# A change to a kernel

A Trainium2 kernel in Tile. Each change is traced through the code before it is run; then its result is given, and at the end why.

## The inputs

From the reference program:

~~~python
D_MODEL = 1024
BATCH = 1
SEQ = 128
DEPTH = 4
DEC_BATCH = 1
DEC_SEQ = 512
PAST_LEN = 128
GRID_W = 64
N_MIXERS = 4
N_DA = (DEPTH + 3) // 4
N_NA = (DEPTH + 2) // 4
N_GQ = (DEPTH + 1) // 4
N_HY = DEPTH // 4
Q_BLOCK = 128
D_FF = 4 * D_MODEL
DA_DH = 64
DA_HEADS = D_MODEL // (2 * DA_DH)
NA_DH = 64
NA_HEADS = D_MODEL // NA_DH
NA_WIN_ROWS = 8
NA_WIN_COLS = 16
GQ_DH = 64
GQ_HEADS = D_MODEL // GQ_DH
GQ_KV_HEADS = 4
GQ_GROUP = GQ_HEADS // GQ_KV_HEADS
HY_ORDER = 2
HY_SHORT = 3
HY_BANDS = 16
HY_EMB = 1 + 2 * HY_BANDS
HY_FFN = 64
HY_DECAY_MIN = 3.07
HY_DECAY_MAX = 15.35
ROPE_BASE = 10000.0
LN_EPS = 1e-5
RMS_EPS = 1e-6
DN_ALPHA = (2 * DEPTH) ** 0.25
DN_BETA = (8 * DEPTH) ** -0.25
NEG_INF = -1e30
kernel_name = "hybrid_diffusion_trunk_step"
_first_inputs = setup_inputs
_narrow_inputs = setup_inputs
~~~

The reference program's inputs, by name, type and shape:

~~~text
x_prompt: float32 [1, 128, 1024]
x_sample: float32 [1, 512, 1024]
c: float32 [1, 1024]
cache_da_k: float32 [1, 1, 128, 8, 128]
cache_da_v: float32 [1, 1, 128, 8, 128]
cache_na_k: float32 [1, 1, 128, 16, 64]
cache_na_v: float32 [1, 1, 128, 16, 64]
cache_gq_k: float32 [1, 1, 128, 4, 64]
cache_gq_v: float32 [1, 1, 128, 4, 64]
c_ctx: float32 [1024]
ada_w: float32 [4, 1024, 6144]
ada_b: float32 [4, 6144]
ln_g: float32 [4, 2, 1024]
ln_b: float32 [4, 2, 1024]
mlp_w1: float32 [4, 1024, 4096]
mlp_w2: float32 [4, 4096, 1024]
da_w_qkv: float32 [1, 1024, 3072]
da_w_o: float32 [1, 1024, 1024]
da_lambda: float32 [1, 4, 64]
da_subln_g: float32 [1, 128]
na_w_qkv: float32 [1, 1024, 3072]
na_w_o: float32 [1, 1024, 1024]
na_rel_bias: float32 [1, 16, 15, 31]
gq_w_qkv: float32 [1, 1024, 1536]
gq_w_o: float32 [1, 1024, 1024]
gq_q_norm: float32 [1, 64]
gq_k_norm: float32 [1, 64]
hy_w_in: float32 [1, 1024, 3072]
hy_short_w: float32 [1, 3, 3072]
hy_short_b: float32 [1, 3072]
hy_ffn_w1: float32 [1, 33, 64]
hy_ffn_b1: float32 [1, 64]
hy_ffn_w2: float32 [1, 64, 64]
hy_ffn_b2: float32 [1, 64]
hy_ffn_freq: float32 [1, 64]
hy_ffn_w3: float32 [1, 64, 4096]
hy_log_decay: float32 [1, 4096]
hy_filter_bias: float32 [1, 2, 1024]
hy_w_o: float32 [1, 1024, 1024]
~~~

## The kernel

This version passes the check below. Parts that the changes do not touch are left out, as marked.

~~~python
import math
from contextlib import ExitStack
import numpy as np
import concourse.bass as bass
import concourse.tile as tile
from concourse import mybir
from concourse._compat import with_exitstack
F32 = mybir.dt.float32
F32R = mybir.dt.float32r
AF = mybir.ActivationFunctionType
ALU = mybir.AluOpType
AX = mybir.AxisListType
PSUM = bass.MemoryType.PSUM
P = 128
D = 1024
KD = D // P
CTX = 128
LAT = 512
TOK = CTX + LAT
NT = TOK // P
HALF = TOK // 2
DFF = 4096
GRID_W = 64
ROWS = LAT // GRID_W
# ... lines 25 to 31 left out
LSZ = KD * TOK
MODS = (0, 1, 3, 4)
GATES = (2, 5)
def lat_order():
    i = np.arange(LAT)
    return (i % ROWS) * GRID_W + i // ROWS
def lat_inverse():
    t = np.arange(LAT)
    return (t % GRID_W) * ROWS + t // GRID_W
def pair_dims():
    lo = np.concatenate([np.arange(0, 16), np.arange(32, 48)])
# ... lines 43 to 49 stand in the diff
    return pair_cols(2 * j * 64, (2 * j + 1) * 64)
def gq_heads(j):
    return (j, j + 4) if j < 4 else (j + 4, j + 8)
def gq_cols(j):
    a, b = gq_heads(j)
    return pair_cols(a * 64, b * 64)
def rope_angles():
    t = lat_order()
    inv = 10000.0 ** (-np.arange(16, dtype=np.float32) / np.float32(16))
# ... lines 59 to 61 left out
    return np.concatenate([row, col], 0).astype(np.float32)
def shape_constants():
# ... lines 64 to 66 left out
    cos32 = np.cos(ang.astype(np.float64)).astype(np.float32)
    sin32 = np.sin(ang.astype(np.float64)).astype(np.float32)
    cosr = np.ones((P, TOK), np.float32)
# ... lines 70 to 78 stand in the diff
    masks = []
    for b, lo in ((0, 0), (1, -8), (3, -16)):
        kc = lo + np.arange(2 * P) // ROWS
        qg, kg = 16 * b + qc, 16 * b + kc
        cs = np.clip(qg - 8, 0, GRID_W - 16)
        inside = (kg[None, :] >= cs[:, None]) & (kg[None, :] < cs[:, None] + 16)
        masks.append(np.where(inside, 0.0, NEG).astype(np.float32))
# ... lines 86 to 88 left out
    w = math.pi * (2 * np.arange(P) + 1) / (2 * CTX)
    arg = np.arange(CTX)[:, None] * w[None, :]
    c["hyfwdc"] = np.stack([np.cos(arg), np.sin(arg)], 1).astype(np.float32)
    c["hyinvc"] = np.stack([np.cos(arg.T) / CTX, np.sin(arg.T) / CTX], 1).astype(np.float32)
    emb = np.zeros((P, TOK), np.float32)
# ... lines 94 to 109 left out
def hy_times():
    e, cp, r = np.meshgrid(np.arange(2), np.arange(GRID_W // 2), np.arange(ROWS), indexing="ij")
# ... lines 112 to 126 left out
def prepare(inp):
# ... lines 128 to 130 left out
    x = np.concatenate([g["x_prompt"][0], g["x_sample"][0][o]], 0)
    d["x_tok"] = x.reshape(NT, P, D).transpose(1, 0, 2)
    d["x_t"] = x.T.reshape(KD, P, TOK).transpose(1, 0, 2)
    d["cvec"] = np.stack([g["c_ctx"], g["c"][0]], -1).reshape(KD, P, 2).transpose(1, 0, 2)
    d["ada_w"] = g["ada_w"]
    d["ada_b"] = g["ada_b"]
    d["ln_t"] = np.stack([g["ln_g"], g["ln_b"]], 2).reshape(DEPTH, 2, 2, KD, P).transpose(4, 0, 1, 2, 3)
    d["ln_g"] = g["ln_g"]
    d["ln_b"] = g["ln_b"]
    d["w1"] = np.stack([np.stack([unit_a(g["mlp_w1"][l], np.arange(f * P, f * P + P)) for f in range(32)]) for l in range(DEPTH)])
    d["w2"] = np.stack([np.stack([unit_b(g["mlp_w2"][l], 4 * ch, q * 256) for ch in range(8) for q in range(4)]) for l in range(DEPTH)])
    for nm, wq, cf in (("da", g["da_w_qkv"][0], da_cols), ("na", g["na_w_qkv"][0], na_cols)):
        d[nm + "_qk"] = np.stack([unit_a(wq, s * D + cf(j)) for j in range(8) for s in range(2)])
        d[nm + "_v"] = np.stack([unit_b(wq, 4 * kh, 2 * D + 256 * gr) for gr in range(4) for kh in range(2)])
    wq = g["gq_w_qkv"][0]
# ... lines 146 to 152 stand in the diff
    ck = g["cache_na_k"][0, 0].reshape(P, D)
    d["na_ck"] = np.stack([ck[:, na_cols(j)].T for j in range(8)])
    ck = g["cache_gq_k"][0, 0].reshape(P, 256)
    d["gq_ck"] = np.stack([ck[:, pair_cols(128 * i, 128 * i + 64)].T for i in range(2)])
    for nm in ("da", "na", "gq"):
        d[nm + "_cv"] = g[f"cache_{nm}_v"].reshape(P, -1)
    d["da_lam"] = g["da_lambda"].reshape(1, 256)
    d["da_sub"] = g["da_subln_g"].reshape(P, 1)
    kc = np.arange(3 * P) // ROWS - 16
    rk = np.arange(3 * P) % ROWS
    qc, rq = np.arange(P) // ROWS, np.arange(P) % ROWS
    rr = rk[None, :] - rq[:, None] + 7
# ... lines 165 to 171 stand in the diff
    d["hy_w2"] = g["hy_ffn_w2"][0]
    d["hy_b"] = np.stack([g["hy_ffn_b1"][0], g["hy_ffn_b2"][0], g["hy_ffn_freq"][0]], 1)
    d["hy_w3"] = g["hy_ffn_w3"][0]
# ... lines 175 to 177 left out
OUT_SHAPES = {
    "y": (TOK, D),
# ... lines 180 to 183 left out
def finish(r):
    y = r["y"]
    out = [y[:CTX][None], y[CTX:][lat_inverse()][None]]
    for nm, cf, n in (("da", da_cols, 8), ("na", na_cols, 8), ("gq", lambda i: pair_cols(128 * i, 128 * i + 64), 2)):
# ... lines 188 to 194 left out
class Trunk:
    HL = 5
    RAW = 3
    NS = 16
    def __init__(self, ctx, tc, a, outs, layers):
        self.ctx, self.tc, self.nc, self.a, self.o, self.layers = ctx, tc, tc.nc, a, outs, layers
        e = ctx.enter_context
        self.base = e(tc.tile_pool(name="base", bufs=1))
        self.psum = e(tc.tile_pool(name="psum", bufs=1, space=PSUM))
        self.dram = e(tc.tile_pool(name="dram", bufs=1, space=bass.MemoryType.DRAM))
        self.wlist = self.weight_order()
        self.wi = 0
        self.wraw, self.whl = {}, {}
        self.w_dma = 0
        self.w_cv = 0
        self.pending = self.after = None
        self.relieve = False
        self.extra = []
        self.tn = 0
    def L(self, dt, name):
        return self.base.tile([P, LSZ], dt, tag="L", bufs=5, name=name)
    def S(self, dt, name, n=640):
        self.tn += 1
        return self.base.tile([P, n], dt, tag="S", bufs=self.NS, name=f"{name}{self.tn}")
    def small(self, n, name):
        self.tn += 1
        return self.base.tile([P, n], F32, tag="small", bufs=12, name=f"{name}{self.tn}")
    def scratch(self, n, name, bufs=2):
        self.tn += 1
        return self.scr.tile([P, n], F32, tag=name, bufs=bufs, name=f"{name}{self.tn}")
    def b1(self, shape, name):
        self.tn += 1
        return self.psum.tile(shape, F32, tag="b1", bufs=4, name=f"{name}{self.tn}")
    def b2(self, shape, name):
        self.tn += 1
        return self.psum.tile(shape, F32, tag="b2", bufs=2, name=f"{name}{self.tn}")
# ... lines 231 to 266 left out
            t = self.base.tile([P, 2, 1024], F32R, tag="hl", bufs=self.HL, name=f"hl{i}")
# ... lines 268 to 280 left out
        mm = self.nc.tensor.matmul
        mm(ps, w[0], x[0], start=start, stop=False)
        mm(ps, w[0], x[1], start=False, stop=False)
        mm(ps, w[1], x[0], start=False, stop=stop)
# ... lines 285 to 299 left out
        self.hmask = b.tile([P, 2], F32, name="hmask")
# ... lines 301 to 326 left out
        bufs = [self.ada_load(l, i) for i in range(ahead)]
        ps = None
# ... lines 329 to 385 left out
        ln, base = (l, 2) if j == 0 else (l + 1, 0)
# ... lines 387 to 394 left out
        self.hl = self.L(F32R, f"hl_{self.tn}").rearrange("p (k t) -> p k t", k=KD)
# ... lines 396 to 398 left out
        st = self.small(12, "st").rearrange("p (a b) -> p a b", a=2)
# ... lines 400 to 407 left out
        nc.scalar.activation(r, r, AF.Identity, bias=rs[:, 1:2], scale=rs[:, 0:1])
# ... lines 409 to 412 left out
        pss = [self.b1([P, 4, P], "lnt") for _ in range(2)]
# ... lines 414 to 446 left out
        p, self.after = self.after, None
# ... lines 448 to 473 left out
        self.after = self.ln_residual
# ... lines 475 to 566 left out
        for _ in ada:
# ... lines 568 to 573 left out
    def v_gen(self, nm, gr, vv, chunks, state):
        nc = self.nc
        us = [self.wget((nm + "_v", 2 * gr + kh)) for kh in range(2)]
        for t in range(NT):
            if t == 3 and self.pending:
                self.flush()
            ps = self.b1([P, 256], "v")
            c = slice(t * P, (t + 1) * P)
            for k in range(KD):
                u, kk = us[k // 4], k % 4
                f = slice(kk * 256, (kk + 1) * 256)
                self.mm3(ps, (self.hh[:, k, c], self.hl[:, k, c]), (u[:, 0, f], u[:, 1, f]), k == 0, k == KD - 1)
                if k == 3:
                    yield 1310
            nc.scalar.copy(vv[:, chunks[t], :], ps)
# ... lines 589 to 621 stand in the diff
    def softmax_stats(self, ps, m):
        self.nc.vector.tensor_reduce(m, ps, axis=AX.XY, op=ALU.max, negate=True)
    def transposed(self, pr, n):
        nc = self.nc
        pt = self.S(F32, "pt", n * P)
        done = 0
        while done < n:
            c = min(3, n - done)
            ps = self.b1([P, 3 * P], "ptp")
            for i in range(c):
                nc.tensor.transpose(ps[:, i * P:(i + 1) * P], pr[:, (done + i) * P:(done + i + 1) * P], self.ident)
            dst = pt[:, done * P:(done + c) * P]
            if c == 3:
                nc.scalar.copy(dst, ps[:, :c * P])
            else:
                nc.vector.tensor_copy(dst, ps[:, :c * P])
            done += c
        return pt
    def run_units(self, units):
        gen, st = {}, {}
        n = len(units)
        feed = lambda: None
        for s in range(n + 3):
            opening = None
            if s < n:
                unit, opening, feed = units[s]
                gen[s] = unit.scores()
                if not opening:
                    next(gen[s])
            if 0 <= s - 1 < n:
                st[s - 1] = next(gen.pop(s - 1))
            if 0 <= s - 2 < n:
                st[s - 2] = units[s - 2][0].transpose(st[s - 2])
            if 0 <= s - 3 < n:
                units[s - 3][0].values(st.pop(s - 3))
            if opening:
                opening()
                feed()
                next(gen[s])
            if s < n:
# ... lines 662 to 686 stand in the diff
        da = l == 0
# ... lines 688 to 713 stand in the diff
                if j % 2 == 0:
                    v = vv[:, gr % 2]
                    nc.sync.dma_start(v[:, cch, :], a[nm + "_cv"][:, gr * 256:(gr + 1) * 256])
                    yield from self.v_gen(nm, gr, v, chunks, nm + "_vs")
# ... lines 718 to 771 stand in the diff
                    stream.append((u, (lambda j=j: opening(j)) if n == 0 else None, feed))
            self.run_units(stream)
            if da:
# ... lines 775 to 781 stand in the diff
        nc.sync.dma_start(t.rearrange("p a b -> p (a b)"), self.a["da_lam"].to_broadcast([P, 256]))
        out = scr.tile([P, 1], F32, name="neglam")
        s = scr.tile([P, 2], F32, name="lams")
        def compute():
# ... lines 786 to 788 left out
            nc.vector.tensor_reduce(s, pr, axis=AX.X, op=ALU.add)
            nc.scalar.activation(s, s, AF.Exp)
# ... lines 791 to 801 stand in the diff
            add(bm[:, 0:256], st[:, 128:384], msk[:, 0])
            eng.memset(bm[:, 256:384], 0.0)
        elif i == 1:
            add(bm[:, 0:192], st[:, 64:256], msk[:, 1, 0:192])
            eng.memset(bm[:, 192:320], 0.0)
            add(bm[:, 320:384], st[:, 256:320], msk[:, 1, 192:256])
        elif i == 2:
            add(bm[:, 0:64], st[:, 64:128], msk[:, 1, 0:64])
            eng.memset(bm[:, 64:192], 0.0)
            add(bm[:, 192:384], st[:, 128:320], msk[:, 1, 64:256])
        else:
            eng.memset(bm[:, 0:128], 0.0)
            add(bm[:, 128:384], st[:, 0:256], msk[:, 2])
        return bm
    def mixer_gq(self, l):
# ... lines 817 to 823 stand in the diff
            gg = scr.tile([P, 4], F32, name="gqg")
            nc.sync.dma_start(gg, a["gq_g"])
            cs = [self.S(F32, "rope") for _ in range(2)]
            for s in range(2):
                nc.sync.dma_start(cs[s], a["rope"][:, s])
            nc.sync.dma_start(vx[:, 5, :], a["gq_cv"])
            for _ in self.v_gen("gq", 0, vx, (0, 1, 2, 3, 4), "gq_vs"):
                pass
            qa = self.L(F32, "qall").rearrange("p (k t) -> p k t", k=KD)
            tab = {}
            for i in range(2):
                t = [self.S(F32, f"tab{i}{s}") for s in range(2)]
# ... lines 836 to 842 stand in the diff
                ps = self.b2([P, 2, 512], "ss")
                for h in range(2):
                    nc.tensor.matmul(ps[:, h, :HALF], hon, sq[:, h * HALF:(h + 1) * HALF], start=True, stop=True)
                rs = sq
# ... lines 847 to 857 stand in the diff
                    return
                nc.vector.tensor_mul(x, x, rs)
                nc.sync.dma_start(self.o["gq_ks"][i], x[:, 0:CTX])
                kcs[i] = scr.tile([P, P], F32, name=f"kc{i}")
# ... lines 862 to 875 stand in the diff
                if len(late) > 1:
# ... lines 877 to 896 stand in the diff
            both = self.L(F32R, f"dft{self.tn}")
            hi, lo = both[:, 0:LSZ // 2], both[:, LSZ // 2:LSZ]
        else:
            hi, lo = self.L(F32R, f"dfth{self.tn}"), self.L(F32R, f"dftl{self.tn}")
        out, at = {}, 0
        for nm in names:
            src = self.a[nm]
            n = int(np.prod(src.shape[1:]))
            flat = src.rearrange("p a b c -> p (a b c)") if len(src.shape) == 4 else (
                src.rearrange("p a b -> p (a b)") if len(src.shape) == 3 else src.rearrange("p a b c d -> p (a b c d)"))
# ... lines 907 to 914 left out
    def sine(self, x):
# ... lines 916 to 918 left out
        c1 = 6.28125
# ... lines 920 to 930 left out
    def hy_filters(self, feed):
# ... lines 932 to 934 left out
        with self.tc.tile_pool(name="hyf", bufs=1) as scr:
# ... lines 936 to 974 left out
                    ab.append(self.base.tile([P, 2, 1024], F32R, tag="hl", bufs=self.HL, name=f"ab{self.tn}").rearrange("p l (t c) -> p l t c", t=2))
# ... lines 976 to 986 left out
        for dst, src in self.stores:
# ... lines 988 to 1063 left out
        ps = self.b1([P, 512], "hsc")
# ... lines 1065 to 1114 left out
        hs = self.base.tile([P, 2, 1024], F32, tag="hl", bufs=self.HL, name=f"hs{self.tn}")
# ... lines 1116 to 1120 left out
        zt = self.base.tile([P, 2, 1024], F32R, tag="hl", bufs=self.HL, name=f"zt{self.tn}").rearrange("p a (t c) -> p a t c", t=4)
# ... lines 1122 to 1134 left out
        py = [self.b1([P, 2, 256], "py") for _ in range(2)]
        wf = work
        self.tn += 1
        yy = self.base.tile([P, 2, 1024], F32R, tag="hl", bufs=self.HL, name=f"yy{self.tn}").rearrange("p a (j c) -> p a j c", j=4)
# ... lines 1139 to 1179 left out
        ps = self.b1([P, 2, 256], "zfc")
# ... lines 1181 to 1198 left out
    def mixer_hy(self, l):
        nc, a = self.nc, self.a
        with self.tc.tile_pool(name=f"hy{l}", bufs=1) as scr:
# ... lines 1202 to 1227 left out
                    def feed(ns):
                        debt[0] += ns
                        while debt[0] > 0 and stop + (1,) not in xs:
                            c = next(gen, None)
                            if c is None:
                                break
                            debt[0] -= c
# ... lines 1235 to 1245 left out
            oth = self.L(F32R, "hoth").rearrange("p (k t) -> p k t", k=KD)
            otl = self.L(F32R, "hotl").rearrange("p (k t) -> p k t", k=KD)
# ... lines 1248 to 1252 left out
    def start(self):
# ... lines 1254 to 1256 left out
        room = self.L(F32, "adaw0")
# ... lines 1258 to 1282 left out
        def feed():
            done[0] += 1
            while done[1] < 27 * done[0] / 45:
                done[1] += 1
                next(ada, None)
                if 4 < done[1] < 10:
                    c = slice((done[1] - 5) * P, (done[1] - 4) * P)
                    nc.sync.dma_start(xt[:, :, c], a["x_t"][:, :, c])
            if done[1] > 13 and done[2] < 3 * NT:
                first_h()
# ... lines 1293 to 1296 left out
        for _ in ada:
# ... lines 1298 to 1307 left out
    def run(self):
        tc = self.tc
        self.start()
        for n, l in enumerate(self.layers):
# ... lines 1312 to 1317 left out
                self.mixer_hy(l)
            with tc.tile_pool(name=f"mlp{l}", bufs=1) as scr:
                self.scr = scr
# ... lines 1321 to 1399 stand in the diff
    nc.gpsimd.tensor_mul(e1, e1, m[:, 5:6].to_broadcast(list(e1.shape)))
    nc.vector.scalar_tensor_tensor(out=e0, in0=e0, scalar=m[:, 4:5], in1=e1, op0=ALU.mult, op1=ALU.add)
def da_out(k, ps, o, ss, t, j):
    k.nc.vector.tensor_copy(o[:, t, j * P:(j + 1) * P], ps)
    junk = k.scratch(P, "junk", 1)
    k.nc.scalar.activation(junk, ps, AF.Square, accum_out=ss[:, t, j:j + 1])
class DaUnit(Unit):
    def __init__(self, k, heads, v, o, j, i, neglam, ss):
        self.k, self.heads, self.v, self.o, self.j, self.i, self.neglam, self.ss = k, heads, v, o, j, i, neglam, ss
        self.qs = slice(i * P, (i + 1) * P)
        self.vcol = slice((j % 2) * P, (j % 2) * P + P)
    def scores(self):
        k, nc, hd = self.k, self.k.nc, self.heads[self.j]
# ... lines 1413 to 1419 stand in the diff
        es = []
        for h, ps in enumerate(pss):
            k.softmax_stats(ps[:, :, :HALF], m[:, h:h + 1])
            e = k.S(F32, "e")
            nc.scalar.activation(e.rearrange("p (a b) -> p a b", a=2), ps[:, :, :HALF], AF.Exp, bias=m[:, h:h + 1], scale=1.0, accum_out=m[:, 2 + h:3 + h])
            es.append(e)
        yield
        da_combine(nc, es[0], es[1], m, self.neglam)
        yield es[0]
    def transpose(self, e):
        return self.k.transposed(e, 5)
    def values(self, pt):
        k, nc = self.k, self.k.nc
        ps = k.b1([P, P], "pv")
        for c in range(5):
# ... lines 1435 to 1447 stand in the diff
        e = k.S(F32, "e", 256).rearrange("p (a b) -> p a b", a=2)
        for h in range(2):
            nc.scalar.activation(e[:, h], ps[:, h], AF.Exp, bias=m[:, h:h + 1], scale=1.0, accum_out=m[:, 2 + h:3 + h])
        yield
# ... lines 1452 to 1479 stand in the diff
    with tc.manual_schedule():
        k.run()
def kernel(**inputs):
    import concourse.bacc as bacc
    from concourse.bass_utils import run_bass_kernel_spmd
    arrays = {"in_" + n: a for n, a in prepare(inputs).items()}
    nc = bacc.Bacc("TRN2", target_bir_lowering=False, num_devices=1)
    a = {n[3:]: nc.dram_tensor(n, v.shape, mybir.dt.from_np(v.dtype), kind="ExternalInput").ap() for n, v in arrays.items()}
    outs = {n: nc.dram_tensor("out_" + n, s, F32, kind="ExternalOutput").ap() for n, s in OUT_SHAPES.items()}
# ... lines 1489 to 1492 left out
~~~

## The check

Each version is built for the chip and then run in the instruction-level simulator with its race detector on. The run must end, and the outputs must be finite and agree with the reference within bounds. A version can fail by a data race, a semaphore race, a deadlock, NaN or inf, wrong values, a read of memory that it has not written, or a refusal by the build. The simulator fills memory that was never written with NaN and refuses most reads of bytes that still belong to an earlier tile. Tile gives a tile its slot at its first write; tiles of one tag take their slots in the order in which the code first writes them, while other ready work may be reordered; a deadlock over slots is found when the kernel is built.

## Change 1, to the kernel above

~~~diff
--- before.py
+++ after.py
@@ -43,7 +43,7 @@
     return lo, lo + 16
 def pair_cols(base_a, base_b):
     lo, hi = pair_dims()
-    return np.concatenate([base_a + lo, base_b + lo, base_a + hi, base_b + hi])
+    return np.concatenate([base_a + lo, base_a + hi, base_b + lo, base_b + hi])
 def da_cols(j):
     return pair_cols(j * 128, j * 128 + 64)
 def na_cols(j):
@@ -70,9 +70,9 @@
     sinr = np.zeros((P, TOK), np.float32)
     for b in range(4):
         cosr[32 * b:32 * b + 32, CTX:] = cos32
-        sinr[32 * b:32 * b + 32, CTX:] = -sin32 if b < 2 else sin32
+        sinr[32 * b:32 * b + 32, CTX:] = sin32 if b % 2 else -sin32
     c["rope"] = np.stack([cosr, sinr], 1)
-    head = (np.arange(P) // 32) % 2
+    head = np.arange(P) // 64
     c["hmask"] = np.stack([np.where(head == 0, 0.125, 0.0), np.where(head == 1, 0.125, 0.0)], 1).astype(np.float32)
     c["hones"] = (head[:, None] == head[None, :]).astype(np.float32)
     qc = np.arange(P) // ROWS
@@ -146,7 +146,8 @@
     d["gq_qk"] = np.stack([unit_a(wq, D + pair_cols(128 * i, 128 * i + 64)) for i in range(2)] + [unit_a(wq, gq_cols(j)) for j in range(8)])
     d["gq_v"] = np.stack([unit_b(wq, 4 * kh, 1280) for kh in range(2)])
     d["hy_in"] = np.stack([unit_a(g["hy_w_in"][0], np.arange(P) + p * D + (2 * gr + ct) * P) for gr, p in hy_parts() for ct in range(2)])
-    for nm, wo in (("da", g["da_w_o"][0]), ("na", g["na_w_o"][0]), ("gq", g["gq_w_o"][0]), ("hy", g["hy_w_o"][0])):
+    rows = np.concatenate([np.arange(h * 64, h * 64 + 64) for j in range(8) for h in gq_heads(j)])
+    for nm, wo in (("da", g["da_w_o"][0]), ("na", g["na_w_o"][0]), ("gq", g["gq_w_o"][0][rows]), ("hy", g["hy_w_o"][0])):
         d[nm + "_o"] = np.stack([unit_b(wo, 4 * kh, q * 256) for q in range(4) for kh in range(2)])
     ck = g["cache_da_k"][0, 0].reshape(P, D)
     d["da_ck"] = np.stack([ck[:, da_cols(j)].T for j in range(8)])
@@ -165,7 +166,7 @@
     cc = np.clip(kc[None, :] - qc[:, None], -15, 15) + 15
     d["na_bias"] = g["na_rel_bias"][0][:, rr, cc]
     both = pair_cols(0, 64) % 64
-    part = np.roll(both, 64)
+    part = both.reshape(2, 2, 32)[:, ::-1].reshape(-1)
     d["gq_g"] = np.stack([g["gq_q_norm"][0][both], g["gq_q_norm"][0][part], g["gq_k_norm"][0][both], g["gq_k_norm"][0][part]], 1)
     d["hy_sw"] = np.concatenate([g["hy_short_w"][0], g["hy_short_b"]], 0).reshape(4, 3, KD, P).transpose(3, 1, 2, 0)
     d["hy_w1"] = g["hy_ffn_w1"][0]
@@ -589,33 +590,41 @@
             yield 1310
         self.settle()
         nc.sync.dma_start(self.o[nm + "_vs"][:, gr * 256:(gr + 1) * 256], vv[:, chunks[0], :])
-    def project(self, nm, i, x):
+    def project(self, nm, i, parts):
         t = self.wget((nm + "_qk", i))
         for half in range(2):
             ps = self.b1([P, HALF], "qk")
             yield from self.half_a(ps, t, half)
-            self.nc.scalar.copy(x[:, half * HALF:(half + 1) * HALF], ps)
+            for dst, t0, t1, scale in parts:
+                a, b = max(t0, half * HALF), min(t1, half * HALF + HALF)
+                if a < b:
+                    src, d = ps[:, a - half * HALF:b - half * HALF], dst[:, a - t0:b - t0]
+                    if scale is None:
+                        self.nc.scalar.copy(d, src)
+                    else:
+                        self.nc.scalar.activation(d, src, AF.Copy, scale=scale)
+    def swapped(self, x, n):
+        sw = self.S(F32, "sw", n)
+        for b in range(4):
+            self.nc.scalar.copy(sw[32 * b:32 * b + 32], x[32 * (b ^ 1):32 * (b ^ 1) + 32])
+        return sw
     def rope(self, x, cs):
         nc = self.nc
-        sw = self.S(F32, "sw")
-        nc.scalar.copy(sw[0:64], x[64:128])
-        nc.scalar.copy(sw[64:128], x[0:64])
+        sw = self.swapped(x, LAT)
         nc.gpsimd.tensor_mul(sw, sw, cs[:, 1])
         nc.vector.tensor_mul(x, x, cs[:, 0])
         nc.vector.tensor_add(x, x, sw)
-    def q_pads(self, x, room=None):
-        nc = self.nc
-        lat = slice(CTX, TOK)
-        pads = []
-        cp = (self.scratch(256, "qc", 1) if room is None else self.S(F32, "qc", 256)).rearrange("p (a b) -> p a b", a=2)
-        for h in range(2):
-            m = self.hmask[:, h:h + 1]
-            hi, lo = (room[:, 2 * h], room[:, 2 * h + 1]) if room is not None else (self.S(F32R, "qh", 512), self.S(F32R, "ql", 512))
-            nc.scalar.activation(hi, x[:, lat], AF.Copy, scale=m)
-            nc.vector.scalar_tensor_tensor(out=lo, in0=x[:, lat], scalar=m, in1=hi.bitcast(F32), op0=ALU.mult, op1=ALU.subtract)
-            nc.vector.tensor_scalar(out=cp[:, h], in0=x[:, 0:CTX], scalar1=m, scalar2=None, op0=ALU.mult)
-            pads.append((hi, lo))
-        return pads, cp
+    def q_stack(self, dst, x, h):
+        own, oth = slice(64 * h, 64 * h + 64), slice(64 - 64 * h, 128 - 64 * h)
+        self.nc.scalar.activation(dst[own], x[own], AF.Copy, scale=0.125)
+        self.nc.vector.scalar_tensor_tensor(out=dst[oth], in0=x[own], scalar=0.125, in1=dst[own].bitcast(F32), op0=ALU.mult, op1=ALU.subtract)
+    def k_stack(self, hi, lo, x, h):
+        nc = self.nc
+        own, oth = slice(64 * h, 64 * h + 64), slice(64 - 64 * h, 128 - 64 * h)
+        nc.scalar.copy(hi[own], x[own])
+        nc.vector.tensor_sub(lo[own], x[own], hi[own].bitcast(F32))
+        nc.scalar.copy(hi[oth], x[own])
+        nc.gpsimd.tensor_sub(lo[oth], x[own], hi[own].bitcast(F32))
     def split(self, hi, lo, x):
         self.nc.scalar.copy(hi, x)
         self.nc.vector.tensor_sub(lo, x, hi.bitcast(F32))
@@ -662,25 +671,27 @@
                 next(gen[s])
             if not opening:
                 feed()
-    def o_split(self, o, gain=None, norm=None):
-        nc = self.nc
-        oth = self.L(F32R, f"oth{self.tn}").rearrange("p (k t) -> p k t", k=KD)
-        otl = self.L(F32R, f"otl{self.tn}").rearrange("p (k t) -> p k t", k=KD)
+    def o_halves(self):
+        return [self.L(F32R, f"{nm}{self.tn}").rearrange("p (k t) -> p k t", k=KD) for nm in ("oth", "otl")]
+    def o_parts(self, o):
+        oth, otl = self.o_halves()
         def split(t):
-            if norm is not None:
-                ov = o[:, t].rearrange("p (h d) -> p h d", h=8)
-                nc.gpsimd.tensor_mul(ov, ov, norm[:, t].unsqueeze(2).to_broadcast([P, 8, P]))
+            c = slice(t * P, (t + 1) * P)
+            self.split(oth[:, :, c], otl[:, :, c], o[:, :, c])
+        return oth, otl, split
+    def o_split(self, o, gain, norm):
+        nc = self.nc
+        oth, otl = self.o_halves()
+        def split(t):
+            ov = o[:, t].rearrange("p (h d) -> p h d", h=8)
+            nc.gpsimd.tensor_mul(ov, ov, norm[:, t].unsqueeze(2).to_broadcast([P, 8, P]))
             c = slice(t * P, (t + 1) * P)
             ps = self.b2([P, KD, P], "ot")
             for k in range(KD):
                 nc.tensor.transpose(ps[:, k], o[:, t, k * P:(k + 1) * P], self.ident)
             hi, lo = oth[:, :, c], otl[:, :, c]
-            if gain is None:
-                nc.scalar.copy(hi, ps)
-                nc.vector.tensor_sub(lo, ps, hi.bitcast(F32))
-            else:
-                nc.scalar.activation(hi, ps, AF.Copy, scale=gain)
-                nc.vector.scalar_tensor_tensor(out=lo, in0=ps, scalar=gain, in1=hi.bitcast(F32), op0=ALU.mult, op1=ALU.subtract)
+            nc.scalar.activation(hi, ps, AF.Copy, scale=gain)
+            nc.vector.scalar_tensor_tensor(out=lo, in0=ps, scalar=gain, in1=hi.bitcast(F32), op0=ALU.mult, op1=ALU.subtract)
         return oth, otl, split
     def mixer_attn(self, l):
         nc, tc, a = self.nc, self.tc, self.a
@@ -688,26 +699,30 @@
         nm = "da" if da else "na"
         with tc.tile_pool(name=f"at{l}", bufs=1) as scr:
             self.scr = scr
-            o = self.L(F32, f"o{l}").rearrange("p (t f) -> p t f", t=NT)
+            o = self.L(F32, f"o{l}").rearrange("p (t f) -> p t f", t=NT if da else KD)
             vv = self.L(F32, f"vv{l}").rearrange("p (a c f) -> p a c f", a=2, c=10)
             def v_of(j):
                 return vv[:, (j // 2) % 2]
             if da:
-                cs = scr.tile([P, 2, TOK], F32, name="rope")
-                nc.sync.dma_start(cs, a["rope"])
+                cs = scr.tile([P, 2, LAT], F32, name="rope")
+                nc.sync.dma_start(cs, a["rope"][:, :, CTX:])
                 ss = scr.tile([P, NT, 8], F32, name="ss")
                 neglam, lam = self.lam(scr)
                 sub = scr.tile([P, 1], F32, name="sub")
                 nc.sync.dma_start(sub, a["da_sub"])
                 chunks = (0, 1, 2, 3, 4)
                 cch = 5
+                cut = LAT
             else:
                 msk = scr.tile([P, 3, 256], F32, name="msk")
                 nc.sync.dma_start(msk, a["namask"])
                 chunks = (0, 1, 2, 4, 5)
                 cch = 3
-                self.strips = {}
-                self.na_strip(0)
+                cut = 256
+                strips = self.base.tile([P, 2, 1024], F32, tag="hl", bufs=self.HL, name="strips")[:, :, 0:768].rearrange("p b (h c) -> p b h c", h=2)
+                def load_strip(j):
+                    nc.sync.dma_start(strips[:, j % 2], a["na_bias"][2 * j:2 * j + 2].rearrange("h p c -> p h c"))
+                load_strip(0)
             heads = {}
             def prep(j):
                 gr = j // 2
@@ -718,54 +733,52 @@
                     if not da:
                         nc.sync.dma_start(v[0:64, 6:10, :], v[64:128, 1:5, :])
                         nc.sync.dma_start(v[64:128, 6:10, :], v[0:64, 2:6, :])
-                q = self.S(F32, "q32")
-                yield from self.project(nm, 2 * j, q)
+                q, qc = self.S(F32, "q32", LAT), self.scratch(2 * P, "qc")
+                ctx = [(qc[:, i * P:(i + 1) * P], 0, CTX, self.hmask[:, i:i + 1]) for i in range(2)]
+                yield from self.project(nm, 2 * j, ctx + [(q, CTX, TOK, None)])
                 if da:
                     self.rope(q, cs)
-                k = self.S(F32, "k32")
-                ck = self.scratch(P, "ck")
-                nc.sync.dma_start(ck, a[nm + "_ck"][j])
-                yield from self.project(nm, 2 * j + 1, k)
-                nc.sync.dma_start(self.o[nm + "_ks"][j], k[:, 0:CTX])
+                k, kc = self.S(F32, "k32"), self.scratch(P, "kc")
+                nc.sync.dma_start(k[:, cut:cut + CTX], a[nm + "_ck"][j])
+                yield from self.project(nm, 2 * j + 1, ((kc, 0, CTX, None), (k[:, 0:cut], CTX, CTX + cut, None), (k[:, cut + CTX:], CTX + cut, TOK, None)))
+                nc.sync.dma_start(self.o[nm + "_ks"][j], kc)
                 if da:
-                    self.rope(k, cs)
-                heads[j] = {"q": q, "k": k, "ck": ck}
+                    self.rope(k[:, 0:LAT], cs)
+                heads[j] = {"q": q, "k": k, "qc": qc, "kc": kc}
+            def filler():
+                for j in range(8):
+                    yield from prep(j)
+            fill = filler()
+            rate = 4400 if da else 4400
+            debt = [0.0]
+            def feed():
+                if self.extra:
+                    self.extra.pop()()
+                debt[0] += rate
+                while debt[0] > 0:
+                    c = next(fill, None)
+                    if c is None:
+                        break
+                    debt[0] -= c
             def opening(j):
-                for _ in preps[j]:
-                    pass
+                while j not in heads:
+                    debt[0] -= next(fill, 0)
                 if da and j == 0:
                     lam()
                 h = heads[j]
-                k = h["k"]
-                h["pads"], h["cp"] = self.q_pads(h["q"])
-                h["kc"] = self.scratch(P, "kc")
-                nc.vector.tensor_copy(h["kc"], k[:, 0:CTX])
-                h["kh"], h["kl"] = self.S(F32R, "kh"), self.S(F32R, "kl")
-                if da:
-                    parts = ((0, LAT, k[:, CTX:]), (LAT, TOK, h["ck"]))
-                else:
-                    parts = ((0, 256, k[:, CTX:CTX + 256]), (256, 384, h["ck"]), (384, 640, k[:, CTX + 256:]))
-                for c0, c1, src in parts:
-                    self.split(h["kh"][:, c0:c1], h["kl"][:, c0:c1], src)
-            preps = [prep(j) for j in range(8)]
+                h["qs"] = [self.S(F32R, "qs", LAT) for _ in range(2)]
+                h["ks"] = [[self.S(F32R, "ks") for _ in range(2)] for _ in range(2)]
+                for i in range(2):
+                    self.q_stack(h["qs"][i], h["q"], i)
+                    self.k_stack(*h["ks"][i], h["k"], i)
+                if not da and j < 7:
+                    load_strip(j + 1)
             stream = []
             for j in range(8):
-                n_units = 5 if da else 9
-                def feed(j=j, debt=[0.0]):
-                    if self.extra:
-                        self.extra.pop()()
-                    if j == 7:
-                        return
-                    debt[0] += (27000 if (j + 1) % 2 == 0 else 13500) / n_units
-                    while debt[0] > 0:
-                        c = next(preps[j + 1], None)
-                        if c is None:
-                            break
-                        debt[0] -= c
                 if da:
                     us = [DaUnit(self, heads, v_of(j), o, j, i, neglam, ss) for i in range(4)]
                 else:
-                    us = [NaUnit(self, heads, v_of(j), o, j, h, i, msk) for h in range(2) for i in range(4)]
+                    us = [NaUnit(self, heads, v_of(j), o, j, i, strips[:, j % 2], msk) for i in range(4)]
                 cu = CtxUnit(self, heads, v_of(j)[:, 0], o, j, neglam if da else None, ss if da else None)
                 us = us[:1] + [cu] + us[1:]
                 for n, u in enumerate(us):
@@ -775,7 +788,7 @@
                 nc.vector.tensor_scalar(out=sub, in0=sub, scalar1=1.0 - LAM_INIT, scalar2=None, op0=ALU.mult)
                 nc.scalar.activation(ss, ss, AF.Sqrt, bias=self.eps[:, 1:2], scale=1.0 / 128)
                 nc.vector.reciprocal(ss, ss)
-            self.out_proj(l, nm, *(self.o_split(o, sub, ss) if da else self.o_split(o)))
+            self.out_proj(l, nm, *(self.o_split(o, sub, ss) if da else self.o_parts(o)))
     def lam(self, scr):
         nc = self.nc
         t = self.S(F32, "lamp", 256).rearrange("p (a b) -> p a b", a=4)
@@ -791,11 +804,8 @@
             nc.vector.tensor_sub(out, s[:, 1:2], s[:, 0:1])
             nc.vector.tensor_scalar(out=out, in0=out, scalar1=-LAM_INIT, scalar2=None, op0=ALU.add)
         return out, compute
-    def na_strip(self, head):
-        self.strips[head] = self.scratch(384, "strip")
-        self.nc.sync.dma_start(self.strips[head], self.a["na_bias"][head])
     def na_bias(self, st, msk, i):
-        bm = self.S(F32, "bm", 384)
+        bm = self.scratch(384, "bm")
         eng = self.nc.gpsimd
         add = eng.tensor_add
         if i == 0:
@@ -817,7 +827,7 @@
         nc, tc, a = self.nc, self.tc, self.a
         with tc.tile_pool(name=f"at{l}", bufs=1) as scr:
             self.scr = scr
-            o = self.L(F32, f"o{l}").rearrange("p (t f) -> p t f", t=NT)
+            o = self.L(F32, f"o{l}").rearrange("p (t f) -> p t f", t=KD)
             vx = scr.tile([P, 6, 256], F32, name="gqv")
             hon = scr.tile([P, P], F32, name="hones")
             nc.sync.dma_start(hon, a["hones"])
@@ -836,7 +846,7 @@
                 for s in range(2):
                     nc.vector.tensor_scalar(out=t[s], in0=cs[s], scalar1=gg[:, 2 * i + s:2 * i + s + 1], scalar2=None, op0=ALU.mult)
                 tab[i] = t
-            kk = [None, None]
+            kk = self.L(F32R, "kk").rearrange("p (i h s t) -> p i h s t", i=2, h=2, s=2)
             kcs = [None, None]
             late = []
             def tail(i, x, sq):
@@ -847,11 +857,9 @@
                 nc.scalar.activation(rs.rearrange("p (a b) -> p a b", a=2), ps[:, :, :HALF], AF.Sqrt, bias=self.eps[:, 1:2], scale=1.0 / 64)
                 nc.vector.reciprocal(rs, rs)
                 t = tab[1] if i < 2 else tab[0]
-                sw = self.S(F32, "sw")
-                nc.scalar.copy(sw[0:64], x[64:128])
-                nc.scalar.copy(sw[64:128], x[0:64])
+                sw = self.swapped(x, TOK)
+                nc.gpsimd.tensor_mul(sw, sw, t[1])
                 nc.vector.tensor_mul(x, x, t[0])
-                nc.vector.tensor_mul(sw, sw, t[1])
                 nc.vector.tensor_add(x, x, sw)
                 if i >= 2:
                     nc.vector.tensor_mul(qa[:, i - 2], x, rs)
@@ -862,14 +870,13 @@
                 nc.vector.tensor_copy(kcs[i], x[:, 0:CTX])
                 ck = self.scratch(P, "ck")
                 nc.sync.dma_start(ck, a["gq_ck"][i])
-                kh, kl = self.S(F32R, "kh"), self.S(F32R, "kl")
-                self.split(kh[:, 0:LAT], kl[:, 0:LAT], x[:, CTX:])
-                self.split(kh[:, LAT:], kl[:, LAT:], ck)
-                kk[i] = (kh, kl)
+                for h in range(2):
+                    self.k_stack(kk[:, i, h, 0, 0:LAT], kk[:, i, h, 1, 0:LAT], x[:, CTX:], h)
+                    self.k_stack(kk[:, i, h, 0, LAT:], kk[:, i, h, 1, LAT:], ck, h)
             for i in range(10):
                 x = self.S(F32, "x32")
                 sq = self.S(F32, "sq")
-                for _ in self.project("gq", i, x):
+                for _ in self.project("gq", i, ((x, 0, TOK, None),)):
                     pass
                 nc.scalar.activation(sq, x, AF.Square)
                 late.append((i, x, sq))
@@ -877,20 +884,24 @@
                     tail(*late.pop(0))
             tail(*late.pop(0))
             heads = {}
-            room = self.L(F32R, "qroom")[:, 0:4096].rearrange("p (a b c) -> p a b c", a=2, b=4)
+            room = self.L(F32R, "qroom")[:, 0:2048].rearrange("p (a b c) -> p a b c", a=2, b=2)
             def opening(j):
-                pads, cp = self.q_pads(qa[:, j], room[:, j % 2])
-                heads[j] = {"pads": pads, "cp": cp, "kh": kk[j // 4][0], "kl": kk[j // 4][1], "kc": kcs[j // 4]}
+                qc = self.S(F32, "qc", 2 * P)
+                for h in range(2):
+                    nc.vector.tensor_scalar(out=qc[:, h * P:(h + 1) * P], in0=qa[:, j, 0:CTX], scalar1=self.hmask[:, h:h + 1], scalar2=None, op0=ALU.mult)
+                    self.q_stack(room[:, j % 2, h], qa[:, j, CTX:], h)
+                i = j // 4
+                heads[j] = {"qs": [room[:, j % 2, h] for h in range(2)], "ks": [[kk[:, i, h, s] for s in range(2)] for h in range(2)], "qc": qc, "kc": kcs[i]}
             stream = []
             for j in range(8):
-                us = [GqUnit(self, heads, vx, o, j, h, i) for h in range(2) for i in range(4)]
-                cu = CtxUnit(self, heads, vx[:, 0], o, j, None, None, gq=True)
+                us = [GqUnit(self, heads, vx, o, j, i) for i in range(4)]
+                cu = CtxUnit(self, heads, vx[:, 0], o, j, None, None, gq_vcol)
                 us = us[:1] + [cu] + us[1:]
                 for n, u in enumerate(us):
-                    stream.append((u, None, (lambda j=j: opening(j + 1)) if n == 4 and j < 7 else lambda: None))
+                    stream.append((u, None, (lambda j=j: opening(j + 1)) if n == 2 and j < 7 else lambda: None))
             opening(0)
             self.run_units(stream)
-            self.out_proj(l, "gq", *self.o_split(o))
+            self.out_proj(l, "gq", *self.o_parts(o))
     def dft_load(self, names):
         nc = self.nc
         if sum(int(np.prod(self.a[nm].shape[1:])) for nm in names) * 2 <= LSZ:
@@ -1321,79 +1332,79 @@
                 self.ada_buf = lambda: self.scratch(2 * D, "adaw", 1)
                 self.mlp(l, nxt, nxt is None)
 class Unit:
-    def score_mm(self, ps, q, kh, kl, cols):
+    def score_mm(self, ps, hd, h, cols):
         mm = self.k.nc.tensor.matmul
-        qh, ql = q
-        for n, (w, x) in enumerate(((qh, kh), (qh, kl), (ql, kh))):
+        for n, ks in enumerate(hd["ks"][h]):
             for dst, c in cols:
-                mm(ps[dst], w[:, self.qs], x[:, c], start=n == 0, stop=n == 2)
-class GqUnit(Unit):
-    def __init__(self, k, heads, v, o, j, h, i):
-        self.k, self.heads, self.v, self.o, self.j, self.h, self.i = k, heads, v, o, j, h, i
+                mm(ps[dst], hd["qs"][h][:, self.qs], ks[:, c], start=n == 0, stop=n == 1)
+    def normalise(self, e, s):
+        self.k.nc.gpsimd.tensor_tensor(out=e, in0=e, in1=s.to_broadcast(list(e.shape)), op=ALU.divide)
+class PairUnit(Unit):
+    def __init__(self, k, heads, v, o, j, i):
+        self.k, self.heads, self.v, self.o, self.j, self.i = k, heads, v, o, j, i
         self.qs = slice(i * P, (i + 1) * P)
-        kv = 2 * (j // 4) + h
-        self.vcol = slice(kv * 64, kv * 64 + 64)
-        self.head = gq_heads(j)[h]
     def scores(self):
         k, hd = self.k, self.heads[self.j]
-        ps = k.b2([P, 2, 512], "s")
-        self.score_mm(ps, hd["pads"][self.h], hd["kh"], hd["kl"], FULL)
+        pss = []
+        for h in range(2):
+            ps = k.b2([P, 2, 512], "s")
+            self.score_mm(ps, hd, h, self.cols)
+            pss.append(ps)
         yield
-        m = k.small(2, "m")
-        k.softmax_stats(ps[:, :, :HALF], m[:, 0:1])
+        m = k.small(4, "m")
+        es = []
+        for h, ps in enumerate(pss):
+            e = self.softmax(ps, h, m[:, 2 * h:2 * h + 1], m[:, 2 * h + 1:2 * h + 2])
+            self.normalise(e, m[:, 2 * h + 1:2 * h + 2])
+            es.append(e)
+        yield
+        yield es
+    def transpose(self, es):
+        return [self.k.transposed(e, self.n) for e in es]
+    def values(self, pts):
+        k, nc = self.k, self.k.nc
+        ps = k.b1([P, P], "pv")
+        for c in range(self.n):
+            for h in range(2):
+                vc = self.vcol(h)
+                nc.tensor.matmul(ps[64 * h:64 * h + 64], self.v[:, self.chunk + c, vc:vc + 64], pts[h][:, c * P:(c + 1) * P], start=c == 0, stop=c == self.n - 1)
+        nc.scalar.copy(self.o[:, self.j, (1 + self.i) * P:(2 + self.i) * P], ps)
+FULL = [((slice(None), h, slice(0, HALF)), slice(h * HALF, (h + 1) * HALF)) for h in range(2)]
+def gq_vcol(j, h):
+    return (2 * (j // 4) + h) * 64
+def na_vcol(j, h):
+    return ((2 * j + h) % 4) * 64
+class GqUnit(PairUnit):
+    n, chunk, cols = 5, 1, FULL
+    def vcol(self, h):
+        return gq_vcol(self.j, h)
+    def softmax(self, ps, h, m, s):
+        k = self.k
+        k.softmax_stats(ps[:, :, :HALF], m)
         e = k.S(F32, "e")
-        k.nc.scalar.activation(e.rearrange("p (a b) -> p a b", a=2), ps[:, :, :HALF], AF.Exp, bias=m[:, 0:1], scale=1.0, accum_out=m[:, 1:2])
-        yield
-        yield e, m
-    def transpose(self, st):
-        e, m = st
-        return self.k.transposed(e, 5), m
-    def values(self, st):
-        pt, m = st
-        k, nc = self.k, self.k.nc
-        ps = k.b1([P, 64], "pv")
-        for c in range(5):
-            nc.tensor.matmul(ps, pt[:, c * P:(c + 1) * P], self.v[:, 1 + c, self.vcol], start=c == 0, stop=c == 4)
-        r = k.small(2, "ri")
-        nc.vector.reciprocal(r[:, 0:1], m[:, 1:2])
-        nc.vector.tensor_scalar(out=self.o[:, 1 + self.i, self.head * 64:self.head * 64 + 64], in0=ps, scalar1=r[:, 0:1], scalar2=None, op0=ALU.mult)
-FULL = [((slice(None), h, slice(0, HALF)), slice(h * HALF, (h + 1) * HALF)) for h in range(2)]
-class NaUnit(Unit):
+        k.nc.scalar.activation(e.rearrange("p (a b) -> p a b", a=2), ps[:, :, :HALF], AF.Exp, bias=m, scale=1.0, accum_out=s)
+        return e
+class NaUnit(PairUnit):
     START = (0, 64, 192, 256)
     CHUNK = (1, 6, 7, 3)
-    def __init__(self, k, heads, v, o, j, h, i, msk):
-        self.k, self.heads, self.v, self.o, self.j, self.h, self.i, self.msk = k, heads, v, o, j, h, i, msk
-        self.qs = slice(i * P, (i + 1) * P)
-        self.head = 2 * j + h
-        self.vcol = slice((self.head % 4) * 64, (self.head % 4) * 64 + 64)
+    n = 3
+    def __init__(self, k, heads, v, o, j, i, strip, msk):
+        super().__init__(k, heads, v, o, j, i)
+        self.strip, self.msk = strip, msk
+        self.chunk = self.CHUNK[i]
+        self.cols = [((slice(None), 0, slice(0, 384)), slice(self.START[i], self.START[i] + 384))]
+    def vcol(self, h):
+        return na_vcol(self.j, h)
     def scores(self):
-        k, nc, hd = self.k, self.k.nc, self.heads[self.j]
-        if self.i == 0 and self.head + 1 < 16:
-            k.na_strip(self.head + 1)
-        bm = k.na_bias(k.strips[self.head], self.msk, self.i)
-        ps = k.b2([P, 2, 512], "s")
-        s0 = self.START[self.i]
-        self.score_mm(ps, hd["pads"][self.h], hd["kh"], hd["kl"], [((slice(None), 0, slice(0, 384)), slice(s0, s0 + 384))])
-        yield
-        m = k.small(4, "m")
+        self.bm = [self.k.na_bias(self.strip[:, h], self.msk, self.i) for h in range(2)]
+        return super().scores()
+    def softmax(self, ps, h, m, s):
+        k, nc = self.k, self.k.nc
         e = k.S(F32, "e", 384)
-        nc.vector.tensor_tensor_reduce(out=e, in0=ps[:, 0, 0:384], in1=bm, op0=ALU.add, op1=ALU.max, scale=1.0, scalar=-3.0e38, accum_out=m[:, 2:3])
-        nc.vector.tensor_scalar(out=m[:, 0:1], in0=m[:, 2:3], scalar1=-1.0, scalar2=None, op0=ALU.mult)
-        nc.scalar.activation(e, e, AF.Exp, bias=m[:, 0:1], scale=1.0, accum_out=m[:, 1:2])
-        yield
-        yield e, m
-    def transpose(self, st):
-        e, m = st
-        return self.k.transposed(e, 3), m
-    def values(self, st):
-        pt, m = st
-        k, nc = self.k, self.k.nc
-        ps = k.b1([P, 64], "pv")
-        for c in range(3):
-            nc.tensor.matmul(ps, pt[:, c * P:(c + 1) * P], self.v[:, self.CHUNK[self.i] + c, self.vcol], start=c == 0, stop=c == 2)
-        r = k.small(2, "ri")
-        nc.vector.reciprocal(r[:, 0:1], m[:, 1:2])
-        nc.vector.tensor_scalar(out=self.o[:, 1 + self.i, self.head * 64:self.head * 64 + 64], in0=ps, scalar1=r[:, 0:1], scalar2=None, op0=ALU.mult)
+        nc.vector.tensor_tensor_reduce(out=e, in0=ps[:, 0, 0:384], in1=self.bm[h], op0=ALU.add, op1=ALU.max, scale=1.0, scalar=-3.0e38, accum_out=m)
+        nc.vector.tensor_scalar(out=m, in0=m, scalar1=-1.0, scalar2=None, op0=ALU.mult)
+        nc.scalar.activation(e, e, AF.Exp, bias=m, scale=1.0, accum_out=s)
+        return e
 def da_combine(nc, e0, e1, m, neglam):
     nc.vector.reciprocal(m[:, 4:6], m[:, 2:4])
     nc.vector.tensor_mul(m[:, 5:6], m[:, 5:6], neglam)
@@ -1413,7 +1424,7 @@
         pss = []
         for h in range(2):
             ps = k.b2([P, 2, 512], "s")
-            self.score_mm(ps, hd["pads"][h], hd["kh"], hd["kl"], FULL)
+            self.score_mm(ps, hd, h, FULL)
             pss.append(ps)
         yield
         m = k.small(6, "m")
@@ -1435,13 +1446,13 @@
             nc.tensor.matmul(ps, pt[:, c * P:(c + 1) * P], self.v[:, 1 + c, self.vcol], start=c == 0, stop=c == 4)
         da_out(k, ps, self.o, self.ss, 1 + self.i, self.j)
 class CtxUnit(Unit):
-    def __init__(self, k, heads, v, o, j, neglam, ss, gq=False):
-        self.k, self.heads, self.v, self.o, self.j, self.neglam, self.ss, self.gq = k, heads, v, o, j, neglam, ss, gq
+    def __init__(self, k, heads, v, o, j, neglam, ss, vcol=na_vcol):
+        self.k, self.heads, self.v, self.o, self.j, self.neglam, self.ss, self.vcol = k, heads, v, o, j, neglam, ss, vcol
     def scores(self):
         k, nc, hd = self.k, self.k.nc, self.heads[self.j]
         ps = k.b1([P, 2, P], "sc")
         for h in range(2):
-            nc.tensor.matmul(ps[:, h], hd["cp"][:, h], hd["kc"], start=True, stop=True)
+            nc.tensor.matmul(ps[:, h], hd["qc"][:, h * P:(h + 1) * P], hd["kc"], start=True, stop=True)
         yield
         m = k.small(6, "m")
         nc.vector.tensor_reduce(m[:, 0:2], ps, axis=AX.X, op=ALU.max, negate=True)
@@ -1452,28 +1463,22 @@
         if self.neglam is not None:
             da_combine(nc, e[:, 0], e[:, 1], m, self.neglam)
         else:
-            nc.vector.reciprocal(m[:, 4:6], m[:, 2:4])
-        yield e, m
-    def transpose(self, st):
-        e, m = st
+            self.normalise(e, m[:, 2:4].unsqueeze(2))
+        yield e
+    def transpose(self, e):
         n = 1 if self.neglam is not None else 2
-        return self.k.transposed(e.rearrange("p a b -> p (a b)"), n), m
-    def values(self, st):
-        pt, m = st
+        return self.k.transposed(e.rearrange("p a b -> p (a b)"), n)
+    def values(self, pt):
         k, nc, j = self.k, self.k.nc, self.j
+        ps = k.b1([P, P], "pv")
         if self.neglam is not None:
-            ps = k.b1([P, P], "pv")
             nc.tensor.matmul(ps, pt[:, 0:P], self.v[:, (j % 2) * P:(j % 2) * P + P], start=True, stop=True)
             da_out(k, ps, self.o, self.ss, 0, j)
             return
-        ps = k.b1([P, 2, 64], "pv")
         for h in range(2):
-            if self.gq:
-                head, vc = gq_heads(j)[h], (2 * (j // 4) + h) * 64
-            else:
-                head, vc = 2 * j + h, ((2 * j + h) % 4) * 64
-            nc.tensor.matmul(ps[:, h], pt[:, h * P:(h + 1) * P], self.v[:, vc:vc + 64], start=True, stop=True)
-            nc.vector.tensor_scalar(out=self.o[:, 0, head * 64:head * 64 + 64], in0=ps[:, h], scalar1=m[:, 4 + h:5 + h], scalar2=None, op0=ALU.mult)
+            vc = self.vcol(j, h)
+            nc.tensor.matmul(ps[64 * h:64 * h + 64], self.v[:, vc:vc + 64], pt[:, h * P:(h + 1) * P], start=True, stop=True)
+        nc.scalar.copy(self.o[:, j, 0:P], ps)
 @with_exitstack
 def trunk_kernel(ctx: ExitStack, tc: tile.TileContext, a, outs, layers=(0, 1, 2, 3)):
     k = Trunk(ctx, tc, a, outs, list(layers))
~~~

### Trace

1. Hunks in order.
- `pair_cols`, `sinr`, `hmask`, `hones`: channel order becomes [a lo, a hi, b lo, b hi], so a head owns 64 adjacent partitions.
- `gq_o` rows permuted; `gq_g` partner column changed.
- `project` takes destination parts; `swapped` takes over the half swaps, `q_stack` replaces `q_pads`, and `k_stack` the splits of the keys.
- `o_parts` splits an already transposed o; `o_split` is kept for da.
- `mixer_attn`: one filler generator, strips in tag "hl", `qc`/`kc` scratch, `qs`/`ks` in tag S.
- `na_bias`: bm moves from S to a two-slot scratch.
- `mixer_gq`: kk becomes an L tile; room shrinks.
- `PairUnit` handles two heads and writes o transposed; `normalise` divides on GpSimd; `CtxUnit` follows.

2. Is the rotary layout consistent? lo is 0..15 and 32..47, hi is lo+16. Blocks are now 0 = a lo, 1 = a hi, 2 = b lo, 3 = b hi. `x[32 * (b ^ 1):...]` pairs 0 with 1 and 2 with 3. The sign is `sin32 if b % 2 else -sin32`, negative for lo, as before. `both.reshape(2, 2, 32)[:, ::-1]` swaps lo and hi within a head, matching. `head = np.arange(P) // 64` gives the mask and block-ones matrix the same grouping. Consistent.

3. Does the stacked product equal the old three-term one? For h=0, `dst[own]` is q hi on partitions 0-63 and `dst[oth]` is q lo on 64-127. `hi` and `lo` of `k_stack` carry the same head's k hi and k lo on both halves. Two matmuls give qh·kh + ql·kh, then qh·kl + ql·kl. That is the old sum plus a tiny term. Both halves of every `qs` and `ks` are written, so there is no NaN. The scale 0.125 is applied once; context queries take it from hmask.

4. Operand legality of the partition shifts. `scalar_tensor_tensor(out=dst[oth], in0=x[own], in1=dst[own])` has both inputs in one quadrant start; the Vector hang described by the Trainium skill ("VectorE: DVE Perf Modes") needs two SBUF inputs starting in different quadrants, so it is not met. Only the output differs. `swapped` uses 32-partition blocks at 0, 32, 64, 96. `nc.gpsimd.tensor_sub(lo[oth], x[own], hi[own]...)` shifts by 64 on GpSimd. The Trainium skill ("GPSIMD Engine Reference") says each core works on its native 16 partitions for tensor_tensor, and does not state whether a shifted output is refused. This stays a risk, not a finding. GpSimd operands are all SBUF.

5. `project` by hand. Da q: `(q, CTX, TOK, None)`. Half 0: a=128, b=320, source 128:320, destination 0:192. Half 1: 320..640, destination 192:512. The context parts write `qc[:, 0:128]` and `qc[:, 128:256]` from half 0 only. Na k, cut=256: [0:256] from tokens 128..384 (split at 320), [384:640] from 384..640, and the cache DMA fills 256:384. All 640 columns are written, in the order the old `parts` had. Da, cut=512: cache at 512:640; the third part is `k[:, 640:]`, empty, with t0=t1=640, so `a < b` is false and nothing is issued. Forming an empty slice is builder behaviour that cannot be read here. `_ks` now stores `kc`, the raw context keys, as the old store before rope did.

6. Filler. Each `prep` asks for v, v, q, k weights in the old order. `opening(j)` does `while j not in heads`, which ends because `prep(j)` sets `heads[j]`. Taking 27000 for even and 13500 for odd j: after opening(0) the debt is near -27000; five feeds add 22000, so prep(1) is forced; at j=3 the feeds get about 7000 into prep(4). It is never more than one j ahead. Could prep(4) overwrite `vv[:, 0]` early? Its last readers are the values of j=1, emitted before, three iterations back. It closes.

7. S slots, NS = 16, Na, worst point. Live: qs and ks 6; q32 and k32 of j+1, 2; at `transpose` of unit s-2: es of s-2 (2) and s-1 (2), pts of s-3 (2), and pts of s-2 being made. When pts[1] is first written, e0 of s-2 has had its last reader, giving 6+2+1+2+2+2 = 15. At opening(j+1): the old 6 have no later reader, new 6 + q,k 2 + es 2 + pts 2 = 12. Each slot's release comes from earlier code, so no cycle. Da holds one e per unit after `da_combine`, fewer, even with sw.

8. bm has two slots and each unit takes two. `NaUnit.scores` builds both eagerly; the softmax consuming them is the last `next(gen[s])` of iteration s, before iteration s+1 builds again. Strip timing: the bm of unit 0 of head pair j is built before `opening(j)`, but `load_strip(j)` ran in `opening(j-1)`; strip 0 loads up front. `load_strip(j+1)` overwrites the buffer of j-1, whose bm adds are already emitted, so Tile orders the write after them. It closes.

9. Does the strips tile starve weights in "hl"? It takes one of HL=5 through the Na mixer, while `v_gen` holds two units. How far `wget` converts ahead stands in left-out lines (231 to 280). A slot deadlock cannot be derived from the printed text.

10. L slots in gq: r, hh, hl, kk, qa are five; room and o are first written after all projections, so they can take hh's and hl's slots. oth and otl come after the units, when kk, qa and room have had their last reads. `kk` is 2·2·2·640 = 5120 = LSZ; room is 2·2·512 = 2048.

11. PV matmuls. `ps[64 * h:64 * h + 64]` with lhsT v [128,64] and rhs pt [128,128]: two accumulation groups interleave in one bank. Does the start of h=1 clear h=0's bits? The Trainium skill ("PSUM") says the zero region covers only the quadrants written and groups in different quadrants are independent; 0-63 and 64-127 are disjoint quadrants. It closes. The output is features by queries, stored at `o[:, j, (1+i)*P...]`, shape [P, 8, 640]; `CtxUnit` fills columns 0:128, so all of o is written before `o_parts`.

12. Feature order. gq chunk j holds heads `gq_heads(j)` and `rows` concatenates exactly those; na holds 2j, 2j+1, the natural order. V columns: `(2 * (j // 4) + h) * 64` and `((2 * j + h) % 4) * 64`, as before. `self.vcol` in `CtxUnit` is an instance attribute, so no bound self is passed.

13. `normalise` divides e by the row sum before the transpose, equal to the old later scaling. Context: e [P,2,128] with `m[:, 2:4].unsqueeze(2)` broadcast. Sums are positive. Whether GpSimd divide is accepted the Trainium skill does not say.

14. Scratch pool for Na: was msk 3K, strip 3K, qc 1K, kc 1K, ck 1K; now msk 3K, bm 3K, qc 2K, kc 1K: equal at 9K. For Da, rope loses 1K, ck 1K, and qc gains 1K. No growth.

15. Weighing: no printed line gives a fault. Remaining risks are the "hl" slot, the shifted GpSimd output, GpSimd divide and the empty slice, all resting on unseen rules. The riskiest new access is the pair of interleaved groups in one pv bank, closed by the disjoint quadrants of `ps[64 * h:64 * h + 64]`. The forecast is a pass.

Verdict before the run: it passes the check (chance of passing: 73 in 100).

### Result

The version was refused by the build.

~~~text
AssertionError: tensor_tensor on nc.gpsimd: divide with in0 dt.float32, in1 dt.float32 and out dt.float32 has no Pool-engine datapath: with a floating-point out the Pool engine runs only pow, or add, subtract and mult on floating-point inputs (neuron-cc: NCC_IBIR766 "the Pool engine only supports pow/add/subtract/mult for float TensorTensor", or NCC_IXCG966 / NCC_IXCG083 when in0 is a 32- or 64-bit integer); use nc.vector.tensor_tensor
  line 786, in mixer_attn: self.run_units(stream)
  line 671, in run_units: next(gen[s])
  line 1358, in scores: self.normalise(e, m[:, 2 * h + 1:2 * h + 2])
  line 1341, in normalise: self.k.nc.gpsimd.tensor_tensor(out=e, in0=e, in1=s.to_broadcast(list(e.shape)), op=ALU.divide)
~~~

## Trying a fix

The message refuses one `tensor_tensor` on `nc.gpsimd`: `divide` on dt.float32 inputs and output has no Pool-engine datapath. Line 1341 in `normalise` issues it, called from line 1358 in `PairUnit.scores`, line 671 and line 786 in `mixer_attn`. Change 1 added that helper in place of the Vector reciprocal and the scaling after the value product. Steps 13 and 15 left the question open. The repair tried here divides every row by its sum with accepted operations, still before the transpose, because `values` now yields features by queries. `nc.vector.reciprocal` on the few sums, then `nc.gpsimd.tensor_mul` with the broadcast, keeps the wide work on GpSimd. One edit in `normalise` serves both callers, `PairUnit.scores` and `CtxUnit.scores`; no other printed GpSimd instruction divides.

~~~diff
--- before.py
+++ after.py
@@ -1339,5 +1339,6 @@
                 mm(ps[dst], hd["qs"][h][:, self.qs], ks[:, c], start=n == 0, stop=n == 1)
     def normalise(self, e, s):
-        self.k.nc.gpsimd.tensor_tensor(out=e, in0=e, in1=s.to_broadcast(list(e.shape)), op=ALU.divide)
+        self.k.nc.vector.reciprocal(s, s)
+        self.k.nc.gpsimd.tensor_mul(e, e, s.to_broadcast(list(e.shape)))
 class PairUnit(Unit):
     def __init__(self, k, heads, v, o, j, i):
~~~

Multiply is a supported Pool operation, and `da_combine` already runs it with a broadcast column. The in-place reciprocal touches only the sums in `m`, which have no later reader, and adds no tile. The message came from the second mixer, so the da code, with its shifted GpSimd output and empty slice, had been traced. What the refusal may have hidden is a slot deadlock over "hl", where `strips` holds one of five, or a fault in `mixer_gq`. A pass is somewhat likelier than not. Chance of passing: 69 in 100.

The patched version passed the check.

The run confirms that the reciprocal and the Pool multiply are accepted at both callers, and that no second fault, such as an "hl" slot deadlock, was hidden; the patched version was not run on a chip. It cures the fault for the check and keeps the normalisation before the transpose, giving up only the single divide instruction.

## Why change 1 failed

The rule that decides the case comes from the message: for `tensor_tensor` with a floating-point output the Pool engine runs only pow, or add, subtract and mult on floating-point inputs. Before the change nothing printed asked it for more. The reciprocals of the row sums ran on `nc.vector`, `values` scaled its output with a Vector multiply, and the printed two-tensor calls on GpSimd were additions and multiplications.

On a chip. The build refuses this version, so no program exists and nothing reaches a chip.

The trace in hindsight. Step 13 went wrong. It looked at the divide on GpSimd, checked only algebra and positive sums, and left its legality open; step 15 then listed it among the remaining risks and still forecast a pass. Its statement that no printed line gives a fault is false: the line with `op=ALU.divide` in `normalise` gives one. The assumption was that an operation no page forbids will be accepted. The printed code offered a warning: the replaced units and the kept `da_combine` used `nc.vector.reciprocal` followed by a multiply, and the other GpSimd two-tensor calls printed were add, subtract and multiply. That pattern suggests, without proving, a narrower Pool operation set.

Step 6 says that each `prep` asks for v, v, q, k weights; under `if j % 2 == 0:` only an even j asks for the two v units, and an odd j asks for q and k alone, which its own costs of 27000 and 13500 reflect.

The shifted GpSimd output of step 4, the empty slice of step 5 and the "hl" tile of step 9 are not what the message names. The patched version leaves all three as they were and passes.

To carry over. When a change moves an elementwise operation to GpSimd, check that exact operation and dtype against what the Pool engine runs: for float tensor_tensor the message allows pow, add, subtract and mult, so a division is not available there as one instruction; it can become a Vector reciprocal and a multiply, as here.
